# Placing SBUF tiles at chosen column offsets inside padded, line-rounded slots

A Trainium2 kernel in Tile, reviewed for correctness before it was run.

## The reference

~~~python
import math
import jax, jax.numpy as jnp
from jax import lax
import numpy as np
D_MODEL = 1024
BATCH = 1
SEQ = 256
DEPTH = 2
N_A = DEPTH // 2
N_B = DEPTH - N_A
H_A = 16
NOPE_A = 64
ROPE_A = 32
V_A = 64
Q_LORA = 768
KV_LORA = 256
WIDTH_A = H_A * V_A
QBLOCK = 128
H_B = 16
HD_B = 64
WIDTH_B = H_B * HD_B
MOBA_BLOCK = 256
MOBA_TOPK = 3
QCHUNK = 8
THETA = 10000.0
LN_EPS = 1e-5
RMS_EPS = 1e-6
ALPHA = (2 * DEPTH) ** 0.25
BETA = (8 * DEPTH) ** (-0.25)
kernel_name = "yoco_mla_moba_gated_deepnorm"
def rope_tables(seq, dim):
    inv = THETA ** (-jnp.arange(0, dim, 2, dtype=jnp.float32) / dim)
    ang = jnp.arange(seq, dtype=jnp.float32)[:, None] * inv[None, :]
    ang = jnp.concatenate([ang, ang], axis=-1)
    return jnp.cos(ang), jnp.sin(ang)
def apply_rope(x, cos, sin):
    x1, x2 = jnp.split(x, 2, axis=-1)
    rot = jnp.concatenate([-x2, x1], axis=-1)
    return (x * cos + rot * sin).astype(x.dtype)
def layer_norm(x, g, b):
    xf = x.astype(jnp.float32)
    mu = jnp.mean(xf, axis=-1, keepdims=True)
    var = jnp.mean(jnp.square(xf - mu), axis=-1, keepdims=True)
    return ((xf - mu) * lax.rsqrt(var + LN_EPS) * g + b).astype(x.dtype)
def rms_norm(x, g):
    xf = x.astype(jnp.float32)
    return (xf * lax.rsqrt(jnp.mean(jnp.square(xf), axis=-1, keepdims=True) + RMS_EPS) * g).astype(x.dtype)
def mla_mixer(x, w_in, q_norm, kv_norm, w_uq, w_ukv, w_o, cos, sin):
    B, S, _ = x.shape
    h = x @ w_in
    c_q, c_kv, k_rope, gate = jnp.split(h, [Q_LORA, Q_LORA + KV_LORA, Q_LORA + KV_LORA + ROPE_A], axis=-1)
    q = (rms_norm(c_q, q_norm) @ w_uq).reshape(B, S, H_A, NOPE_A + ROPE_A)
    q_nope = q[..., :NOPE_A]
    q_rope = apply_rope(q[..., NOPE_A:], cos[None, :, None, :], sin[None, :, None, :])
    kv = (rms_norm(c_kv, kv_norm) @ w_ukv).reshape(B, S, H_A, NOPE_A + V_A)
    k_nope, v = kv[..., :NOPE_A], kv[..., NOPE_A:]
    k_rope = apply_rope(k_rope, cos[None], sin[None])
    scale = (NOPE_A + ROPE_A) ** -0.5
    outs = []
    for i in range(S // QBLOCK):
        q0, kend = i * QBLOCK, (i + 1) * QBLOCK
        s = (jnp.einsum('bqhd,bkhd->bhqk', q_nope[:, q0:kend], k_nope[:, :kend])
             + jnp.einsum('bqhr,bkr->bhqk', q_rope[:, q0:kend], k_rope[:, :kend])).astype(jnp.float32) * scale
        q_pos = q0 + jnp.arange(QBLOCK)
        mask = jnp.arange(kend)[None, :] <= q_pos[:, None]
        p = jax.nn.softmax(jnp.where(mask, s, -jnp.inf), axis=-1).astype(v.dtype)
        outs.append(jnp.einsum('bhqk,bkhd->bqhd', p, v[:, :kend]))
    o = jnp.concatenate(outs, axis=1).reshape(B, S, WIDTH_A)
    return (o * jax.nn.silu(gate)) @ w_o
def moba_shared_kv(x, w_kv, cos, sin):
    B, S, _ = x.shape
    kv = x @ w_kv
    k = kv[..., :WIDTH_B].reshape(B, S, H_B, HD_B)
    v = kv[..., WIDTH_B:].reshape(B, S, H_B, HD_B)
    k = apply_rope(k, cos[None, :, None, :], sin[None, :, None, :])
    nb = -(-S // MOBA_BLOCK)
    pad = nb * MOBA_BLOCK - S
    k = jnp.pad(k, ((0, 0), (0, pad), (0, 0), (0, 0)))
    v = jnp.pad(v, ((0, 0), (0, pad), (0, 0), (0, 0)))
    k_blocks = k.reshape(B, nb, MOBA_BLOCK, H_B, HD_B).transpose(0, 3, 1, 2, 4)
    v_blocks = v.reshape(B, nb, MOBA_BLOCK, H_B, HD_B).transpose(0, 3, 1, 2, 4)
    cnt = jnp.clip(S - jnp.arange(nb) * MOBA_BLOCK, 1, MOBA_BLOCK).astype(jnp.float32)
    k_mean = (jnp.sum(k_blocks.astype(jnp.float32), axis=3) / cnt[:, None]).astype(k.dtype)
    return k_blocks, v_blocks, k_mean
def moba_mixer(x, k_blocks, v_blocks, k_mean, w_in, w_o, cos, sin):
    B, S, _ = x.shape
    nb = k_blocks.shape[2]
    h = x @ w_in
    q, gate = h[..., :WIDTH_B], h[..., WIDTH_B:]
    q = apply_rope(q.reshape(B, S, H_B, HD_B), cos[None, :, None, :], sin[None, :, None, :])
    q = q.transpose(0, 2, 1, 3)
    gs = jnp.einsum('bhsd,bhnd->bhsn', q, k_mean).astype(jnp.float32)
    q_blk = jnp.arange(S) // MOBA_BLOCK
    past = jnp.arange(nb)[None, :] < q_blk[:, None]
    gs = jnp.where(past, gs, -jnp.inf)
    topk = min(MOBA_TOPK, nb)
    _, idx = lax.top_k(gs, topk)
    valid = idx < q_blk[:, None]
    n_chunks = S // QCHUNK
    q_c = q.reshape(B, H_B, n_chunks, QCHUNK, HD_B).transpose(2, 0, 1, 3, 4)
    idx_c = idx.reshape(B, H_B, n_chunks, QCHUNK, topk).transpose(2, 0, 1, 3, 4)
    valid_c = valid.reshape(B, H_B, n_chunks, QCHUNK, topk).transpose(2, 0, 1, 3, 4)
    starts = jnp.arange(n_chunks, dtype=jnp.int32) * QCHUNK
    b_ix = jnp.arange(B)[:, None, None, None]
    h_ix = jnp.arange(H_B)[None, :, None, None]
    scale = HD_B ** -0.5
    def attend(args):
        qq, ii, vv, start = args
        k_sel = k_blocks[b_ix, h_ix, ii]
        v_sel = v_blocks[b_ix, h_ix, ii]
        qb = start // MOBA_BLOCK
        k_own = lax.dynamic_index_in_dim(k_blocks, qb, axis=2, keepdims=False)
        v_own = lax.dynamic_index_in_dim(v_blocks, qb, axis=2, keepdims=False)
        s_sel = jnp.einsum('bhcd,bhctkd->bhctk', qq, k_sel).astype(jnp.float32) * scale
        s_sel = jnp.where(vv[..., None], s_sel, -jnp.inf).reshape(B, H_B, QCHUNK, topk * MOBA_BLOCK)
        s_own = jnp.einsum('bhcd,bhkd->bhck', qq, k_own).astype(jnp.float32) * scale
        k_pos = qb * MOBA_BLOCK + jnp.arange(MOBA_BLOCK)
        q_pos = start + jnp.arange(QCHUNK)
        s_own = jnp.where(k_pos[None, :] <= q_pos[:, None], s_own, -jnp.inf)
        p = jax.nn.softmax(jnp.concatenate([s_sel, s_own], axis=-1), axis=-1).astype(qq.dtype)
        p_sel = p[..., :topk * MOBA_BLOCK].reshape(B, H_B, QCHUNK, topk, MOBA_BLOCK)
        p_own = p[..., topk * MOBA_BLOCK:]
        return (jnp.einsum('bhctk,bhctkd->bhcd', p_sel, v_sel)
                + jnp.einsum('bhck,bhkd->bhcd', p_own, v_own))
    o = lax.map(attend, (q_c, idx_c, valid_c, starts))
    o = o.transpose(1, 0, 3, 2, 4).reshape(B, S, WIDTH_B)
    return (o * jax.nn.silu(gate)) @ w_o
def setup_inputs(seed: int = 0) -> dict:
    key = jax.random.key(seed)
    ks = jax.random.split(key, 14)
    def nrm(k, shape, fan_in, scale=1.0):
        return jax.random.normal(k, shape, jnp.float32) * (scale * fan_in ** -0.5)
    x = jax.random.normal(ks[0], (BATCH, SEQ, D_MODEL), jnp.float32)
    mla_w_in = nrm(ks[1], (N_A, D_MODEL, Q_LORA + KV_LORA + ROPE_A + WIDTH_A), D_MODEL)
    mla_q_norm = 1.0 + 0.02 * jax.random.normal(ks[2], (N_A, Q_LORA), jnp.float32)
    mla_kv_norm = 1.0 + 0.02 * jax.random.normal(ks[3], (N_A, KV_LORA), jnp.float32)
    mla_w_uq = nrm(ks[4], (N_A, Q_LORA, H_A * (NOPE_A + ROPE_A)), Q_LORA)
    mla_w_ukv = nrm(ks[5], (N_A, KV_LORA, H_A * (NOPE_A + V_A)), KV_LORA)
    mla_w_o = nrm(ks[6], (N_A, WIDTH_A, D_MODEL), WIDTH_A, BETA)
    moba_w_kv = nrm(ks[7], (D_MODEL, 2 * WIDTH_B), D_MODEL)
    moba_w_in = nrm(ks[8], (N_B, D_MODEL, 2 * WIDTH_B), D_MODEL)
    moba_w_o = nrm(ks[9], (N_B, WIDTH_B, D_MODEL), WIDTH_B, BETA)
    ln_g = 1.0 + 0.02 * jax.random.normal(ks[10], (DEPTH, D_MODEL), jnp.float32)
    ln_b = 0.02 * jax.random.normal(ks[11], (DEPTH, D_MODEL), jnp.float32)
    return {"x": x, "mla_w_in": mla_w_in, "mla_q_norm": mla_q_norm, "mla_kv_norm": mla_kv_norm,
            "mla_w_uq": mla_w_uq, "mla_w_ukv": mla_w_ukv, "mla_w_o": mla_w_o,
            "moba_w_kv": moba_w_kv, "moba_w_in": moba_w_in, "moba_w_o": moba_w_o,
            "ln_g": ln_g, "ln_b": ln_b}
def reference(x, mla_w_in, mla_q_norm, mla_kv_norm, mla_w_uq, mla_w_ukv, mla_w_o,
              moba_w_kv, moba_w_in, moba_w_o, ln_g, ln_b):
    S = x.shape[1]
    cos_a, sin_a = rope_tables(S, ROPE_A)
    cos_b, sin_b = rope_tables(S, HD_B)
    shared = None
    for layer in range(DEPTH):
        if layer < N_A:
            y = mla_mixer(x, mla_w_in[layer], mla_q_norm[layer], mla_kv_norm[layer],
                          mla_w_uq[layer], mla_w_ukv[layer], mla_w_o[layer], cos_a, sin_a)
        else:
            if shared is None:
                shared = moba_shared_kv(x, moba_w_kv, cos_b, sin_b)
            j = layer - N_A
            y = moba_mixer(x, shared[0], shared[1], shared[2], moba_w_in[j], moba_w_o[j], cos_b, sin_b)
        x = layer_norm(ALPHA * x + y, ln_g[layer], ln_b[layer])
    return x
_drawn_inputs = setup_inputs
def setup_inputs(seed=0):
    import zlib
    import numpy as np
    out = dict(_drawn_inputs(seed))
    spreads = {}
    factors = {'mla_q_norm': 8.0, 'mla_kv_norm': 8.0}
    for name, (base, spread) in spreads.items():
        noise = np.random.default_rng([zlib.crc32(name.encode()), seed]).standard_normal(out[name].shape)
        drawn = base * np.exp(spread * noise) if base else spread * noise
        out[name] = __import__('jax').numpy.asarray(drawn.astype(out[name].dtype))
    for name, factor in factors.items():
        out[name] = (out[name] * factor).astype(out[name].dtype)
    return out
~~~

## The kernel before

This version passed the check below.

~~~python
import numpy as np
import concourse.bass as bass
import concourse.tile as tile
from concourse import mybir
from concourse._compat import with_exitstack
F32 = mybir.dt.float32
F32R = mybir.dt.float32r
BF16 = mybir.dt.bfloat16
AF = mybir.ActivationFunctionType
ALU = mybir.AluOpType
P = 128
D = 1024
S = 256
H = 16
THETA = 10000.0
LN_EPS = 1e-5
RMS_EPS = 1e-6
ALPHA = (2 * 2) ** 0.25
SCALE_A = 96.0 ** -0.5
SCALE_B = 64.0 ** -0.5
NEG = -1.0e30
SWAP = [(i + 16) % 32 for i in range(32)]
GATES_FIRST = 2
RAW_BUFS = 5
HL_BUFS = 6
G_BUFS = 5
LAG = 8
PSUM_BUFS = {"s": 2, "pt": 2, "pv": 1, "proj": 3}
POOL = {
    ('gm', 'a'): (3, 4, 5,),
    ('gm', 'b'): (0, 1, 2, 4, 5, 6,),
    ('nm', 'a'): (2, 4, 5, 6,),
    ('nm', 'b'): (3, 4, 5, 6,),
    ('oa', 'a'): (0, 1, 4, 6, 7,),
    ('oa', 'b'): (4, 6,),
    ('og', 'a'): (0, 1, 2, 3,),
    ('og', 'b'): (0, 3, 5, 6,),
    ('ql',): (1,),
    ('qr',): (0,),
    ('rb',): ((0, 1), (1, 0), (2, 0), (2, 1), (3, 1),),
    ('rl',): ((0, 0), (0, 1), (1, 0), (1, 1), (2, 0), (2, 1), (3, 1),),
}
POOL = {h + (i if isinstance(i, tuple) else (i,)) for h, v in POOL.items() for i in v}
W_I = 1000.0
HOLD_F = 0.2
MARGIN = 400
HEAT = 12
PAIR = 1.1
PLAIN = 2
LATE = 2000
def on(*key):
    return "pool" if key in POOL else "dve"
class Val:
    def __init__(self, pool, shape, dtype, tag, bufs):
        self.pool, self.shape, self.dtype, self.tag, self.bufs = pool, shape, dtype, tag, bufs
        self.t = None
        self.bank = tag in PSUM_BUFS
        self.log = []
        self.ops = []
    def tile(self):
        if self.t is None:
            self.t = self.pool.tile(self.shape, self.dtype, tag=self.tag, name=self.tag, bufs=self.bufs)
        return self.t
    def at(self, key):
        return View(self, key, ())
    def __getitem__(self, i):
        return View(self, None, (lambda a: a[i],))
    def rearrange(self, *a, **k):
        return View(self, None, ()).rearrange(*a, **k)
    def bc(self, shape):
        return View(self, None, ()).bc(shape)
class View:
    def __init__(self, val, key, steps):
        self.val, self.key, self.steps = val, key, steps
    def _add(self, fn):
        return View(self.val, self.key, self.steps + (fn,))
    def at(self, key):
        return View(self.val, key, self.steps)
    def __getitem__(self, i):
        return self._add(lambda a: a[i])
    def rearrange(self, *x, **k):
        return self._add(lambda a: a.rearrange(*x, **k))
    def bc(self, shape):
        return self._add(lambda a: a.to_broadcast(shape))
    def f32(self):
        return self._add(lambda a: a.bitcast(F32))
    def ap(self):
        a = self.val.tile()
        for s in self.steps:
            a = s(a)
        return a
def A(x):
    if isinstance(x, View):
        return x.ap()
    return x.tile() if isinstance(x, Val) else x
class Op:
    __slots__ = ("eng", "dur", "fn", "preds", "succs", "n", "prio", "left", "ready", "end", "size", "lock", "start", "k", "late")
LAT = {"pe": 200, "act": 135, "dve": 132, "pool": 82, "sp": 0}
class Schedule:
    def __init__(self):
        self.ops = []
        self.tags = {}
    def val(self, pool, shape, dtype, tag, bufs=1):
        v = Val(pool, shape, dtype, tag, bufs)
        self.tags.setdefault((id(pool), tag), []).append(v)
        return v
    def op(self, eng, dur, fn, r, w, size=0, lock=False, k=1):
        o = Op()
        o.eng, o.dur, o.fn, o.n, o.size = eng, dur, fn, len(self.ops), size
        o.preds, o.succs = {}, []
        o.lock, o.k, o.late = lock or eng == "pool", k, 0
        for lst, wr in ((r, False), (w, True)):
            for x in lst:
                if isinstance(x, Val):
                    x = View(x, None, ())
                if not isinstance(x, View):
                    continue
                v, k = x.val, x.key
                keep = []
                for e in v.log:
                    hit = e[0] is None or k is None or e[0] == k
                    clash = v.bank and e[1].eng != eng
                    if (clash or hit and (wr or e[2])) and e[1] is not o:
                        o.preds[e[1].n] = True
                        if wr and not v.bank and (k is None or e[0] == k):
                            continue
                    keep.append(e)
                keep.append((k, o, wr))
                v.log = keep
                if not v.ops or v.ops[-1] is not o:
                    v.ops.append(o)
        self.ops.append(o)
        return o
    def lat(self, a, b):
        if a.eng == b.eng:
            return 0 if a.eng in ("pe", "sp") else 60
        return LAT[a.eng] + {"pool": 40, "pe": MARGIN}.get(b.eng, 0)
    def order(self):
        ops = self.ops
        for o in ops:
            for p in o.preds:
                ops[p].succs.append(o)
        extra = {}
        for vals in self.tags.values():
            b = vals[0].bufs
            for i in range(len(vals) - b):
                if vals[i].ops and vals[i + b].ops:
                    for a in vals[i].ops[-2:]:
                        if a.n < vals[i + b].ops[0].n:
                            extra.setdefault(a.n, []).append(vals[i + b].ops[0])
        total = len(ops)
        bl = [0.0] * total
        for o in reversed(ops):
            m = 0.0
            for s in o.succs:
                m = max(m, bl[s.n] + self.lat(o, s))
            for s in extra.get(o.n, ()):
                m = max(m, bl[s.n])
            bl[o.n] = m + o.dur + (2000 + o.size / 360 if o.eng == "sp" else 0)
            o.prio = bl[o.n] - W_I * o.n
        for o in ops:
            o.left, o.ready = len(o.preds), 0.0
        free = {e: 0.0 for e in ("pe", "act", "dve", "pool", "sp")}
        avail = {e: [] for e in free}
        done, born = {}, set()
        nexts = {k: 0 for k in self.tags}
        users = {}
        for vals in self.tags.values():
            for v in vals:
                users[id(v)] = len(v.ops)
        vend = {}
        for o in ops:
            if o.left == 0:
                avail[o.eng].append(o)
        dma, warm, port = 0.0, 3400.0, (0.0, None)
        out = []
        while len(out) < total:
            best = None
            for e, lst in avail.items():
                fe = free[e]
                c, t0 = [], None
                for o in lst:
                    t, ok, new = max(fe, o.ready), True, {}
                    if o.lock and port[1] != e:
                        t = max(t, port[0])
                    for v in self.touch[o.n]:
                        if id(v) in born:
                            continue
                        k = (id(v.pool), v.tag)
                        i = nexts[k] + new.get(k, 0)
                        if self.tags[k][i] is not v:
                            ok = False
                            break
                        new[k] = i + 1 - nexts[k]
                        i -= v.bufs
                        if i >= 0:
                            z = done.get(id(self.tags[k][i]))
                            if z is None:
                                ok = False
                                break
                            t = max(t, z)
                    if ok:
                        c.append((t, o))
                        if t0 is None or t < t0:
                            t0 = t
                if not c:
                    continue
                pick = None
                for t, o in c:
                    if t <= t0 and (pick is None or (o.prio, -o.n) > (pick[1].prio, -pick[1].n)):
                        pick = (t, o)
                end = pick[0] + pick[1].dur
                for t, o in c:
                    if t < end and o.prio > pick[1].prio + 1 and t - pick[0] < HOLD_F * pick[1].dur:
                        pick = (t, o)
                asked = max(fe, pick[1].ready)
                if best is None or (pick[0], asked) < best[:2]:
                    best = (pick[0], asked, pick[1])
            t, _, o = best
            e = o.eng
            avail[e].remove(o)
            for v in self.touch[o.n]:
                if id(v) not in born:
                    born.add(id(v))
                    nexts[id(v.pool), v.tag] += 1
            dur = o.dur
            if e == "pe" and warm > 0:
                dur += min(dur, warm)
                warm -= dur
            free[e] = t + dur
            o.end = t + dur
            if o.lock:
                port = (t + dur, e)
            if e == "sp":
                x = max(t + 1100, dma)
                dma = x + o.size / 330.0
                o.end = dma + 1300 + o.late
            for s in o.succs:
                s.left -= 1
                s.ready = max(s.ready, o.end + self.lat(o, s))
                if s.left == 0:
                    avail[s.eng].append(s)
            for v in self.touch[o.n]:
                users[id(v)] -= 1
                vend[id(v)] = max(vend.get(id(v), 0.0), o.end)
                if users[id(v)] == 0:
                    done[id(v)] = vend[id(v)] + 100
            out.append(o)
        return out
    def emit(self):
        self.touch = [[] for _ in self.ops]
        for vals in self.tags.values():
            for v in vals:
                for o in v.ops:
                    self.touch[o.n].append(v)
        self.out = self.order()
        for o in self.out:
            o.fn()
PLAN_B = [[('r', 0), ('r', 1)],
          [('g', 0), ('r', 2), ('r', 3)],
          [('r', 4), ('g', 1)],
          [('r', 5), ('r', 6), ('g', 2)],
          [('g', 3)],
          [('r', 7), ('g', 4)],
          [('g', 5)],
          [('g', 6)],
          [('g', 7)]]
PLAN_A = [[('k', 2), ('g', 2)],
          [('g', 3), ('k', 3)],
          [],
          [('k', 4), ('g', 4), ('k', 5), ('g', 5)],
          [('g', 6), ('k', 6)],
          [('k', 7)],
          [],
          [('g', 7)]]
def _order():
    o = [("g1", k) for k in range(8)] + [("kr", 0)]
    o += [("ga", c) for c in range(GATES_FIRST)]
    o += [("qr", c) for c in range(4)] + [("kq", 0), ("kq", 1), ("uv", 0), ("uv", 1)]
    for step in PLAN_A:
        o += [("ga" if nm == "g" else "kq", i) for nm, i in step]
    o += [("oa", k) for k in range(8)] + [("vb", k) for k in range(8)]
    for step in PLAN_B:
        for nm, i in step:
            o += [("gb", i)] if nm == "g" else [("qb", i), ("kb", i)]
    o += [("ob", k) for k in range(8)]
    return o
ORDER = _order()
@with_exitstack
def trunk(ctx, tc, W0, xtok, W, gq, gkv, lng, lnb, cosa, sina, coska, sinka, cosb, sinb, maskd, identd, out):
    nc = tc.nc
    PS = bass.MemoryType.PSUM
    cp = ctx.enter_context(tc.tile_pool(name="cp", bufs=1))
    wp = ctx.enter_context(tc.tile_pool(name="wp", bufs=1))
    tp = ctx.enter_context(tc.tile_pool(name="tp", bufs=2))
    pp = ctx.enter_context(tc.tile_pool(name="pp", bufs=2, space=PS))
    ctx.enter_context(tc.manual_schedule())
    sc = Schedule()
    def C(shape, tag, dtype=F32):
        return sc.val(cp, shape, dtype, tag)
    def T(shape, tag, bufs=2, dtype=F32):
        return sc.val(tp, shape, dtype, tag, bufs)
    def bank(tag):
        return sc.val(pp, [P, 512], F32, tag, PSUM_BUFS[tag])
    def is_ps(x):
        return isinstance(x, (View, Val)) and (x.val if isinstance(x, View) else x).pool is pp
    def dma(o, i, size, part=False, r=None, late=0):
        sc.op("sp", 650 if part else 525, lambda: nc.sync.dma_start(A(o), A(i)), [i] if r is None else r, [o], size).late = late
    def act(o, i, n, func=AF.Copy, scale=1.0, bias=0.0, accum=None):
        dur = (n + (61 if is_ps(i) else 112)) / 1.2
        dur += 93 * (accum is not None) + 93 * isinstance(scale, (View, Val)) + 93 * isinstance(bias, (View, Val))
        def go():
            if func is AF.Copy:
                nc.scalar.copy(A(o), A(i))
            elif accum is None:
                nc.scalar.activation(A(o), A(i), func, bias=A(bias), scale=A(scale))
            else:
                nc.scalar.activation(A(o), A(i), func, bias=A(bias), scale=A(scale), accum_out=A(accum))
        sc.op("act", dur, go, [i, scale, bias], [o] + ([accum] if accum is not None else []))
    def tt(o, a, b, op, n, eng="dve"):
        dur = (n + 66) / 0.96 if eng == "dve" else 900 if op is ALU.pow else 165 + 2.13 * n
        e = nc.vector if eng == "dve" else nc.gpsimd
        sc.op(eng, dur, lambda: e.tensor_tensor(A(o), A(a), A(b), op=op), [a, b], [o], lock=not (is_ps(a) or is_ps(b)))
    def stt(o, a, s, b, op0, op1, n):
        dur = (n + 66) / 0.96 + 60 * isinstance(s, (View, Val))
        sc.op("dve", dur, lambda: nc.vector.scalar_tensor_tensor(A(o), A(a), A(s), A(b), op0=op0, op1=op1), [a, s, b], [o],
              lock=not (is_ps(a) or is_ps(b)))
    def ts(o, a, s1, s2, op0, op1, n, eng):
        e = nc.vector if eng == "dve" else nc.gpsimd
        dur = 130 + 0.52 * n if eng == "dve" else 220 + 0.91 * n
        if s2 is None:
            fn = lambda: e.tensor_scalar(A(o), A(a), A(s1), None, op0=op0)
        else:
            fn = lambda: e.tensor_scalar(A(o), A(a), A(s1), s2, op0=op0, op1=op1)
        sc.op(eng, dur, fn, [a, s1], [o], lock=not is_ps(a) and n > 8)
    def mms(calls, o, r, dur):
        def go():
            for (out_, lt, rh, st, sp_) in calls:
                nc.tensor.matmul(A(out_), A(lt), A(rh), start=st, stop=sp_, skip_group_check=True)
        sc.op("pe", dur, go, r, o if isinstance(o, list) else [o], k=len(calls))
    def mm_cost(n):
        return max(109, 3 + 0.449 * n)
    def passes(o, ah, al, bh, bl, start, stop, n, r=None):
        mms([(o, ah, bh, start, False), (o, ah, bl, False, False), (o, al, bh, False, stop)],
            o, [ah, al, bh, bl], 3 * mm_cost(n))
    def transposes(o, pairs, r):
        def go():
            for (x, y) in pairs:
                nc.tensor.transpose(A(x), A(y), A(ident))
        sc.op("pe", 109 * len(pairs), go, r + [ident], [o], k=len(pairs))
    def split(h, l, src, n, scale=None, eng="dve"):
        if scale is None:
            act(h, src, n)
            tt(l, src, h.f32(), ALU.subtract, n, eng)
        else:
            act(h, src, n, AF.Identity, scale=scale)
            stt(l, src, scale, h.f32(), ALU.mult, ALU.subtract, n)
    xh, xl = C([P, 8, S], "x_h", F32R), C([P, 8, S], "x_l", F32R)
    U = {name: u for u, name in enumerate(ORDER)}
    hls = {}
    extra = {}
    state = {"raw": 0, "hl": 0}
    raws = {}
    def load_raw():
        u = state["raw"]
        n = {"qr": 768, "kr": 512}.get(ORDER[u][0], 1024)
        r = sc.val(wp, [P, 1280], F32, "raw", RAW_BUFS)
        if u < 8:
            for c0, c1 in ((0, 512), (512, 1280)) if u < PLAIN else ((0, 1280),):
                dma(r[:, c0:c1].at(c0), W0[u, :, c0:c1], (c1 - c0) * 512, late=LATE * (u > 0))
            split(xh[:, u, :].at(u), xl[:, u, :].at(u), r[:, 0:S].at(0), S)
        else:
            dma(r[:, 0:n].at(0), W[u - 8, :, 0:n], n * 512)
        raws[u] = r
        state["raw"] += 1
    def weights(name, k):
        u = U[name, k]
        while state["hl"] <= u:
            v = state["hl"]
            if v not in raws:
                load_raw()
            nm, kk = ORDER[v]
            n = {"qr": 768, "kr": 512}.get(nm, 1024)
            if nm == "kr":
                hl = sc.val(wp, [P, 1024], F32R, "wh", HL_BUFS).rearrange("p (a b c) -> p a b c", b=2, c=64)
                r = raws.pop(v)[:, 0:n].rearrange("p (a c) -> p a c", c=64)
                split(hl[:, :, 0, :].at(0), hl[:, :, 1, :].at(1), r, n)
                hls[v] = hl.rearrange("p a b c -> p a (b c)")
                state["hl"] += 1
                continue
            if nm in ("oa", "vb", "ob") and kk >= 6:
                if kk == 6:
                    extra["h"] = C([P, 2, 1024], "x_h", F32R)
                    extra["l"] = C([P, 2, 1024], "x_l", F32R)
                h, l = extra["h"][:, kk - 6].at(kk), extra["l"][:, kk - 6].at(kk)
            else:
                h = sc.val(wp, [P, 1024], F32R, "wh", HL_BUFS)[:, :]
                l = sc.val(wp, [P, 1024], F32R, "wl", HL_BUFS)[:, :]
            r = raws.pop(v)
            parts = [(c, c + S) for c in range(S, n, S)] if v < PLAIN else [(0, n)]
            for c0, c1 in parts:
                cs, rs = slice(c0, c1), slice(c0 + S * (v < 8), c1 + S * (v < 8))
                split(h[:, cs].at((kk, c0)), l[:, cs].at((kk, c0)), r[:, rs].at(512 if v < PLAIN else 0), c1 - c0, eng=on("w", nm, kk))
            hls[v] = (h, l, kk, v < PLAIN)
            state["hl"] += 1
        return hls[u]
    def wsl(w, c0, c1):
        h, l, kk, early = w
        key = (kk, c0 // S * S if early else 0)
        return h[:, c0:c1].at(key), l[:, c0:c1].at(key)
    def const(src, shape, name, rows=None):
        t = C(shape, name)
        dma(t if rows is None else t[rows], src, shape[-1] * 4 * shape[0])
        return t
    junk = C([P, S], "junk", BF16)
    sc.op("dve", 80, lambda: nc.vector.memset(A(junk), 0.0), [], [junk])
    heat = bank("pv")
    for i in range(HEAT):
        mms([(heat[:, :S], junk[:, :P], junk, True, True)], heat, [junk], 108)
    first_raws = []
    for k in range(PLAIN):
        load_raw()
        first_raws.append(raws[k])
        weights("g1", k)
    ones, eps_r, mhalf = C([P, 1], "ones"), C([P, 1], "eps"), C([P, 1], "mhalf")
    for t, val in ((ones, 1.0), (eps_r, RMS_EPS), (mhalf, -0.5)):
        sc.op("dve", 60, lambda t=t, val=val: nc.vector.memset(A(t), val), [], [t])
    def xs(k):
        return xh[:, k, :].at(k), xl[:, k, :].at(k)
    def chunk(o, w, c0, rhs, ks):
        for i, k in enumerate(ks):
            ah, al = rhs(k)
            h, l = wsl(w, c0 + i * P, c0 + (i + 1) * P)
            passes(o, h, l, ah, al, i == 0, i == len(ks) - 1, S)
    def token_products(name, nk, lhs, tags, lag, done, last=None):
        banks = [None, None]
        n1 = nk * (3 if last else 1)
        for i in range(max(nk, n1 + lag)):
            for tok in range(2):
                j = i - lag * tok
                if not 0 <= j < (n1 if tok else nk):
                    continue
                if j == 0:
                    banks[tok] = [bank(t) for t in tags[tok]]
                k = j % nk
                w = weights(name, k)
                parts = ((0, 512), (512, 1024))
                if tok and last:
                    parts = (((0, 512), (512, 768), (768, 1024))[j // nk],)
                for c0, c1 in parts:
                    h, l = wsl(w, c0, c1)
                    ah, al = lhs(k, tok)
                    o = banks[tok][j // nk if tok and last else c0 // 512][:, 0:c1 - c0]
                    passes(o, ah, al, h, l, k == 0, k == nk - 1, c1 - c0)
                if tok and last:
                    if k == nk - 1:
                        last(o, c0, c1)
                elif j == nk - 1:
                    done(tok, banks[tok])
    g1 = [bank("s"), bank("s"), bank("pt"), bank("pt")]
    ch, cl = C([P, 8, S], "act_h", F32R), C([P, 8, S], "act_l", F32R)
    def ckv(k):
        return ch[:, k, :].at(k), cl[:, k, :].at(k)
    def cq(k):
        return ch[:, 2 + k, :].at(2 + k), cl[:, 2 + k, :].at(2 + k)
    for k in range(8):
        w = weights("g1", k)
        a, b = xs(k)
        for c in range(8):
            o = g1[c // 2][:, (c % 2) * S:(c % 2) * S + S]
            if k < PLAIN and c < 2:
                u, v = first_raws[k][:, S + c * P:S + (c + 1) * P].at(0), first_raws[k][:, 0:S].at(0)
                mms([(o, u, v, k == 0 and c == 0, False)], o, [u, v], 436)
                continue
            h, l = wsl(w, c * P, (c + 1) * P)
            if k < PLAIN:
                mms([(o, h, a, k == 0 and c % 2 == 0, False), (o, h, b, False, False)], o, [h, a, b], 2 * mm_cost(S))
                if c % 2:
                    for i in (1, 0):
                        l = wsl(w, (c - i) * P, (c - i + 1) * P)[1]
                        o = g1[c // 2][:, (1 - i) * S:(1 - i) * S + S]
                        mms([(o, l, a, False, False)], o, [l, a], mm_cost(S))
                continue
            passes(o, h, l, a, b, k == 0 and c % 2 == 0, k == 7, S)
        if k == 4:
            gqs = const(gq, [P, 6], "gqs")
            gkvs = const(gkv, [P, 2], "gkvs")
            ident = const(identd, [P, P], "ident")
        if k == 6:
            kas = C([P, 2, S], "lng")
            dma(kas[64:128, 0, :], coska, 64 * 1024)
            dma(kas[64:128, 1, :], sinka, 64 * 1024)
        if k == 7:
            cosas = const(cosa, [P, S], "cosas")
            sinas = const(sina, [P, S], "sinas")
    def square(b):
        sq = T([P, 512], "t512")
        act(sq, g1[b], 512, AF.Square)
        return sq
    def row_power(sq, n, name):
        ss = bank("proj")
        for t in range(2):
            mms([(ss[:, t:t + 1], sq[:, t * P:t * P + P], ones, True, True)], ss, [sq, ones], 215)
        r = C([P, 2], name)
        act(r, ss[:, 0:2], 2, AF.Identity, scale=1.0 / n, bias=eps_r)
        tt(r, r, mhalf.bc([P, 2]), ALU.pow, 230, "pool")
        return r
    kvsq = square(0)
    for j in range(6):
        b, c = 1 + j // 2, j % 2
        h, l = cq(j)
        split(h, l, g1[b][:, c * S:(c + 1) * S], S, scale=gqs[:, j:j + 1])
    tt(kvsq[:, 0:S], kvsq[:, 0:S], kvsq[:, S:], ALU.add, S)
    rk = row_power(kvsq, 256, "rk")
    kr_ps = bank("pv")
    wkr = weights("kr", 0)
    for k in range(8):
        a, b = xs(k)
        mms([(kr_ps[:, :S], wkr[:, k, :], a, k == 0, False), (kr_ps[:, :S], wkr[:, k, :], b, False, k == 7)],
            kr_ps, [wkr, a, b], 218)
    rbp = bank("proj")
    for t in range(2):
        mms([(rbp[:, t * P:(t + 1) * P], rk[:, t:t + 1].bc([P, P]), ident, True, True)], rbp, [rk, ident], 325)
    rb = C([P, S], "lnb")
    act(rb, rbp[:, :S], S)
    for c in range(2):
        t = T([P, S], "t256")
        stt(t, g1[0][:, c * S:(c + 1) * S], gkvs[:, c:c + 1], rb, ALU.mult, ALU.mult, S)
        h, l = ckv(c)
        split(h, l, t, S)
    Gs = {}
    def gate(name, j, rhs):
        ps = bank("proj")
        chunk(ps[:, :S], weights(name, j), 0, rhs, range(8))
        t = T([P, S], "t256")
        act(t, ps[:, :S], S, AF.Tanh, scale=0.5)
        g = T([P, S], "G", G_BUFS)
        stt(g, t, 1.0, ps[:, :S], ALU.add, ALU.mult, S)
        Gs[j] = g
    for j in range(GATES_FIRST):
        gate("ga", j, xs)
    qsq = C([P, 512], "lnb")
    for b in range(1, 4):
        sq = square(b)
        if b == 1:
            first = sq
        else:
            tt(qsq, first if b == 2 else qsq, sq, ALU.add, 512, "pool")
    KQ = [C([P, 4, 2, S], "kq%d" % s) for s in range(2)]
    NOPE, ROPE = (slice(0, 64), slice(64, 128)), (slice(64, 128), slice(0, 64))
    for s in range(2):
        sc.op("pool", 1000, lambda s=s: nc.gpsimd.memset(A(KQ[s][ROPE[s], :, 0, :]), 0.0), [], [KQ[s].at(("k", b)) for b in range(4)])
    t2, t1 = T([P, S], "t256"), T([P, S], "t256")
    act(t2[64:128, :], kr_ps[0:64, :S], S)
    tt(t1[64:128, :], kr_ps[64:128, :S], t2[64:128, :], ALU.add, S)
    tt(t2[64:96, :], t1[96:128, :], kas[96:128, 1, :], ALU.mult, S)
    tt(t1[64:96, :], t1[64:96, :], kas[64:96, 0, :], ALU.mult, S)
    tt(t1[64:96, :], t1[64:96, :], t2[64:96, :], ALU.add, S)
    for v in range(2):
        for s in range(2):
            o = KQ[s][ROPE[s].start + 32 * v:ROPE[s].start + 32 * v + 32, v:4:2, 0, :]
            sc.op("act", 520, lambda o=o, t1=t1: nc.scalar.copy(A(o), A(t1[64:96, None, :].bc([32, 2, S]))), [t1],
                  [o.at(("k", v)), o.at(("k", v + 2))])
    QR = []
    for g in range(2):
        ps = bank("proj")
        for ab in range(2):
            chunk(ps[:, ab * S:(ab + 1) * S], weights("qr", 2 * g + ab), 0, cq, range(6))
        p3 = ps.rearrange("p (a b) -> p a b", b=S)
        t1, t2 = T([P, 2, S], "t512"), T([P, 2, S], "t512b")
        tt(t1, p3, cosas[:, None, :].bc([P, 2, S]), ALU.mult, 512)
        sc.op("dve", 650, lambda t2=t2, p3=p3: nc.vector.stream_shuffle(A(t2), A(p3), SWAP), [p3], [t2])
        tt(t2, t2, sinas[:, None, :].bc([P, 2, S]), ALU.mult, 512, on("ql", g))
        QR.append((t1, t2))
    def rope_queries(p):
        for s in range(2):
            o, (x, y) = KQ[s][ROPE[s], p % 4:p % 4 + 2, 1, :], (t[ROPE[s], p % 4 // 2, None, :].bc([64, 2, S]) for t in QR[p // 4])
            sc.op("dve", 600, lambda o=o, x=x, y=y: nc.vector.tensor_tensor(A(o), A(x), A(y), op=ALU.add), [x, y],
                  [o.at(("r", p % 4)), o.at(("r", p % 4 + 1))], lock=True)
    def kq_mla(p):
        if p % 2 == 0:
            rope_queries(p)
        w = weights("kq", p)
        ps = bank("proj")
        chunk(ps[:, :S], w, 0, ckv, range(2))
        chunk(ps[:, S:], w, 2 * P, cq, range(6))
        o, i = zip(*((KQ[s][NOPE[s], p % 4].at(("n", p % 4)), ps[NOPE[s]].rearrange("p (a b) -> p a b", b=S)) for s in range(2)))
        act(o[0], i[0], 512)
        sc.op("dve", 600, lambda: nc.vector.tensor_copy(A(o[1]), A(i[1])), [i[1]], [o[1]])
    def scores(la, p, heads, keys, scale):
        es, banks = [], [bank("s"), bank("s")]
        if la == "a":
            for ps, (q, k), kk in zip(banks, heads, keys):
                mms([(ps[:, 0:S], q[:, P:S].at(None), k.at(None), True, True),
                     (ps[:, S:S + P], q[:, 0:P].at(None), k[:, 0:P].at(None), True, True)], ps, kk, 642)
        else:
            for (late, early), kk, ps in zip(heads, keys, banks):
                o = ps[:, 0:S]
                mms([(o, q[:, P:S].at(None), k.at(None), i == 0, i == len(late) - 1) for i, (q, k) in enumerate(late)],
                    o, kk, 118 * len(late))
                mms([(ps[:, S:S + n], q[:, 0:P].at(None), k.at(None), i == 0, i == len(early) - 1)
                     for i, (q, k, n) in enumerate(early)], ps, kk, 118 * len(early))
        for ps in banks:
            e = T([P, 384], "e", 3)
            st = T([P, 6], "st", 4)
            if la == "b":
                tt(e[:, S:].at(1), ps[:, 384:512], masks[:, P:], ALU.add, P)
            for b, (o0, n) in enumerate(((0, S), (S, P))):
                cs = slice(o0, o0 + n)
                msk = masks[:, b * P:] if la == "a" or b == 0 else e[:, cs].at(1)
                def ttr(e=e, ps=ps, st=st, b=b, cs=cs, msk=msk):
                    nc.vector.tensor_tensor_reduce(
                        A(e[:, cs]), A(ps[:, cs]), A(msk), scale=A(scale[b]), scalar=3.0e38,
                        op0=ALU.add, op1=ALU.min, accum_out=A(st[:, b:b + 1]))
                sc.op("dve", (n + 66) / 0.96 + 70, ttr, [ps, msk, scale[b]], [e.at(b), st.at(b)])
                act(e[:, cs].at(b), e[:, cs].at(b), n, AF.Exp, scale=-1.0, bias=st[:, b:b + 1].at(b), accum=st[:, 2 + b:3 + b].at(b))
            sc.op("dve", 80, lambda st=st: nc.vector.reciprocal(A(st[:, 4:6]), A(st[:, 2:4])), [st], [st.at(2)])
            for b, (o0, n) in enumerate(((0, S), (S, P))):
                cs = slice(o0, o0 + n)
                ts(e[:, cs].at(b), e[:, cs].at(b), st[:, 4 + b:5 + b].at(2), 0.5, ALU.mult, ALU.mult, n, on("nm", la, p))
            es.append(e)
        return es
    def transp(es):
        r = []
        for e in es:
            pt = bank("pt")
            transposes(pt, [(pt[:, i * P:(i + 1) * P], e[:, c0:c0 + P]) for i, c0 in enumerate((S, 0, P))], [e])
            t = T([P, 384], "pt", 6)
            act(t, pt[:, :384], 384)
            r.append(t)
        return r
    def values(la, ps_, pts, Vt, ogh, ogl):
        ps, calls, used = bank("pv"), [], []
        for j, p in enumerate(ps_):
            for t in range(2):
                for s in range(2):
                    v = Vt[:, t, 2 * p + s, :].at((t, (2 * p + s) // 8))
                    calls.append((ps[64 * s:64 * s + 64, j * S + t * P:j * S + S], v, pts[j][s][:, t * S:S + t * P], t == 0, t == 1))
                    used += [v, pts[j][s]]
        mms(calls, ps, used, 250 + 642 * len(ps_))
        for j, p in enumerate(ps_):
            oa = T([P, S], "oa")
            tt(oa, ps[:, j * S:(j + 1) * S], Gs.pop(p), ALU.mult, S)
            split(ogh[:, p, :].at(p), ogl[:, p, :].at(p), oa, S, eng=on("og", la, p))
    def value_evac(Vt, banks, tok):
        for hf in range(2):
            src = banks[hf].rearrange("p (a b) -> p a b", b=64)
            act(Vt[:, tok, 8 * hf:8 * hf + 8, :].at((tok, hf)), src, 512)
    def attention(la, heads, fill, scale, Vt, ogh, ogl):
        done = []
        for i in range(8):
            hd, keys = heads(i)
            es = scores(la, i, hd, keys, scale)
            fill(i)
            if len(done) == 2:
                values(la, (i - 2, i - 1), done, Vt, ogh, ogl)
                done = []
            done.append(transp(es))
        values(la, (6, 7), done, Vt, ogh, ogl)
    def heads_mla(p):
        b = p % 4
        return [(KQ[s][:, b, 1], KQ[s][:, b, 0]) for s in range(2)], [[KQ[s].at((x, b)) for x in "nrk"] for s in range(2)]
    tt(qsq[:, 0:S], qsq[:, 0:S], qsq[:, S:], ALU.add, S, "pool")
    sca = row_power(qsq, 768, "sca")
    ts(sca, sca, -SCALE_A, None, ALU.mult, None, 2, "pool")
    masks = const(maskd, [P, S], "masks")
    ogh, ogl = C([P, 8, S], "big_h", F32R), C([P, 8, S], "big_l", F32R)
    kq_mla(0)
    kq_mla(1)
    V = C([P, 2, H, 64], "V")
    def lhs_kv(k, tok):
        return tuple(t[:, k, tok * P:(tok + 1) * P].at(k) for t in (ch, cl))
    token_products("uv", 2, lhs_kv, (("proj", "proj"), ("proj", "proj")), 2, lambda tok, bk: value_evac(V, bk, tok))
    def fill_a(step):
        for nm, i in PLAN_A[step]:
            if nm == "k":
                kq_mla(i)
            else:
                gate("ga", i, xs)
    attention("a", heads_mla, fill_a, [sca[:, 1:2], sca[:, 0:1]], V, ogh, ogl)
    def load_ln(layer):
        gb, bb = C([P, D], "lng"), C([P, D], "lnb")
        dma(gb, lng[layer:layer + 1, :].to_broadcast([P, D]), 4096 * P)
        dma(bb, lnb[layer:layer + 1, :].to_broadcast([P, D]), 4096 * P)
        return gb, bb
    def layer_norm(banks, res, z, gb, bb):
        st, mv = T([P, 2, 6], "bst"), T([P, 4], "mv")
        cols = [slice(0, 512), slice(512, 1024)]
        for hf, cs in enumerate(cols):
            stt(z[:, cs].at(hf), res[:, cs].at(hf if res is z else None), ALPHA, banks[hf], ALU.mult, ALU.add, 512)
            sc.op("dve", 600, lambda hf=hf, cs=cs: nc.vector.bn_stats(A(st[:, hf, :]), A(z[:, cs])), [z.at(hf)], [st.at(hf)])
        sc.op("dve", 80, lambda: nc.vector.bn_aggr(A(mv[:, 0:2]), A(st)), [st], [mv.at(0)])
        ts(mv[:, 2:3].at(1), mv[:, 1:2].at(0), LN_EPS, None, ALU.add, None, 1, "dve")
        tt(mv[:, 3:4].at(2), mv[:, 2:3].at(1), mhalf, ALU.pow, 150, "pool")
        for hf, cs in enumerate(cols):
            stt(z[:, cs].at(hf), z[:, cs].at(hf), mv[:, 0:1].at(0), gb[:, cs], ALU.subtract, ALU.mult, 512)
        for hf, cs in enumerate(cols):
            stt(z[:, cs].at(hf), z[:, cs].at(hf), mv[:, 3:4].at(2), bb[:, cs], ALU.mult, ALU.add, 512)
    def lhs_of(th, tl):
        return lambda k, tok: tuple(t[:, k, tok * P:(tok + 1) * P].at(k) for t in (th, tl))
    x1h, x1l = C([P, 8, S], "act_h", F32R), C([P, 8, S], "act_l", F32R)
    gb, bb = load_ln(0)
    x1 = [C([P, D], "m%d" % t) for t in range(2)]
    def finish_a(tok, bk):
        xt = sc.val(wp, [P, 1280], F32, "raw", RAW_BUFS)[:, 0:D]
        dma(xt, xtok[:, tok, :], 4096 * P)
        layer_norm(bk, xt, x1[tok], gb, bb)
        for q in range(2):
            pt = bank("pt")
            transposes(pt, [(pt[:, i * P:(i + 1) * P], x1[tok][:, (4 * q + i) * P:(4 * q + i + 1) * P]) for i in range(4)],
                       [x1[tok].at(q)])
            src = pt.rearrange("p (a b) -> p a b", b=P)
            key = (q, tok)
            cs = slice(tok * P, (tok + 1) * P)
            split(x1h[:, 4 * q:4 * q + 4, cs].at(key), x1l[:, 4 * q:4 * q + 4, cs].at(key), src, 512)
    def lhs_x1(k, tok):
        return tuple(t[:, k, tok * P:(tok + 1) * P].at((k // 4, tok)) for t in (x1h, x1l))
    def x1s(k):
        return x1h[:, k, :], x1l[:, k, :]
    token_products("oa", 8, lhs_of(ogh, ogl), (("proj", "proj"), ("s", "s")), LAG, finish_a)
    VB = C([P, 2, H, 64], "V")
    token_products("vb", 8, lhs_x1, (("proj", "proj"), ("pv", "proj")), LAG, lambda tok, bk: value_evac(VB, bk, tok))
    gb, bb = load_ln(1)
    cosbs = const(cosb, [P, S], "cosbs")
    sinbs = const(sinb, [P, S], "sinbs")
    half, moves = {}, []
    HT = [C([P, 2, 4, S], t, F32R) for t in ("kq0", "kq1", "x_l")]
    for t in HT:
        sc.op("pool", 600, lambda t=t: nc.gpsimd.memset(A(t[64:128, :, 2, :].f32()), 0.0), [], [t.at("z")])
    def rope_moba(c):
        g, u = c // 2, c % 2
        ps = bank("proj")
        chunk(ps[:, :S], weights("qb", c), 0, x1s, range(8))
        chunk(ps[:, S:], weights("kb", c), 0, x1s, range(8))
        p3 = ps.rearrange("p (a b) -> p a b", b=S)
        tc_, ts_ = T([P, 2, S], "t512"), T([P, 2, S], "t512b")
        tt(tc_, p3, cosbs[:, None, :].bc([P, 2, S]), ALU.mult, 512)
        tt(ts_, p3, sinbs[:, None, :].bc([P, 2, S]), ALU.mult, 512)
        if u == 0:
            half[g] = (tc_, ts_)
            return
        ac, as_ = half.pop(g)
        tt(ac, ac, ts_, ALU.subtract, 512, on("rb", g, 0))
        tt(tc_, tc_, as_, ALU.add, 512, on("rb", g, 1))
        R = C([P, 2, 4, S], "x_h", F32R)
        for v, t in ((0, ac), (1, tc_)):
            split(R[:, v, 1:3, :].at((v, 0)), R[:, v, 0:4:3, :].at((v, 1)), t, 512, eng=on("rl", g, v))
        moves.extend((2 * g + j, R, 64 * j) for j in range(2))
    def move_heads(step):
        while moves and moves[0][0] - 3 <= step:
            p, R, base = moves.pop(0)
            hd = HT[p % 3]
            for s in range(2):
                r0 = base + 32 * s
                for v in range(2):
                    dma(hd[32 * v:32 * v + 32, s, 0:3, :].at((s, v, 0)).f32(), R[r0:r0 + 32, v, 1:4, :].at(None).f32(), 98304, True)
                    dma(hd[64 + 32 * v:96 + 32 * v, s, 0:2, :].at((s, v, 1)).f32(), R[r0:r0 + 32, v, 0:4:2, :].at(None).f32(), 65536, True)
    def heads_moba(p):
        hd = HT[p % 3]
        keys = [[hd.at((s, v, w)) for v in range(2) for w in range(2)] + [hd.at("z")] for s in range(2)]
        return [([(hd[:, s, 0, :], hd[:, s, 1, :]), (hd[:, s, 0, :], hd[:, s, 2, :])], [(hd[:, s, 0, :], hd[:, s, 1:3, 0:P], S)])
                for s in range(2)], keys
    ogh2, ogl2 = C([P, 8, S], "big_h", F32R), C([P, 8, S], "big_l", F32R)
    def fill_b(step):
        for nm, i in PLAN_B[step + 1]:
            if nm == "r":
                rope_moba(i)
            else:
                gate("gb", i, x1s)
            move_heads(step)
        move_heads(step)
    fill_b(-1)
    attention("b", heads_moba, fill_b, [-SCALE_B, -SCALE_B], VB, ogh2, ogl2)
    def finish_b(tok, bk):
        layer_norm(bk, x1[tok], x1[tok], gb, bb)
        for hf in range(2):
            cs = slice(512 * hf, 512 * hf + 512)
            dma(out[tok][:, cs], x1[tok][:, cs].at(hf), 2048 * P)
    st4, mv4 = C([P, 4, 6], "bst4"), C([P, 4], "mv4")
    def last_b(o, c0, c1):
        z = x1[1]
        stt(z[:, c0:c1].at(c0), z[:, c0:c1].at(None), ALPHA, o, ALU.mult, ALU.add, c1 - c0)
        for q in range(c0 // S, c1 // S):
            sc.op("dve", 340, lambda q=q: nc.vector.bn_stats(A(st4[:, q, :]), A(z[:, q * S:q * S + S])), [z.at(c0)], [st4.at(q)])
        if c0 == 0:
            ts(st4[:, 0, 2:3].at(0), st4[:, 0, 2:3].at(0), D * LN_EPS, None, ALU.add, None, 1, "dve")
        if c1 < D:
            return
        sc.op("dve", 80, lambda: nc.vector.bn_aggr(A(mv4[:, 0:2]), A(st4)), [st4], [mv4.at(0)])
        tt(mv4[:, 2:3].at(1), mv4[:, 1:2].at(0), mhalf, ALU.pow, 5, "pool")
        y = C([P, 2, D], "act_h")[:, 0]
        def step(a, b, one):
            zi, yo = z[:, a:b].at(max(k for k in (0, 512, 768) if k <= a)), y[:, a:b].at(a // S)
            if one:
                stt(yo, zi, mv4[:, 0:1].at(0), gb[:, a:b], ALU.subtract, ALU.mult, b - a)
            else:
                stt(yo, yo, mv4[:, 2:3].at(1), bb[:, a:b], ALU.mult, ALU.add, b - a)
        for q in range(3):
            step(q * S, q * S + S, True)
        for q in range(2):
            step(q * S, q * S + S, False)
        dma(out[1][:, 0:512], y[:, 0:512], 2048 * P, r=[y.at(0), y.at(1)])
        step(768, 1024, True)
        for q in (2, 3):
            step(q * S, q * S + S, False)
            dma(out[1][:, q * S:q * S + S], y[:, q * S:q * S + S], 1024 * P, r=[y.at(q)])
    token_products("ob", 8, lhs_of(ogh2, ogl2), (("proj", "proj"), ("s", "s", "proj")), LAG, finish_b, last_b)
    sc.emit()
def _tables(dim):
    inv = (np.float32(THETA) ** (-np.arange(0, dim, 2, dtype=np.float32) / np.float32(dim))).astype(np.float32)
    ang = np.arange(S, dtype=np.float32)[:, None] * inv[None, :]
    return np.cos(ang).astype(np.float32).T, np.sin(ang).astype(np.float32).T
def _units(a):
    w_in = a["mla_w_in"][0]
    uq = a["mla_w_uq"][0].reshape(768, H, 96)
    ukv = a["mla_w_ukv"][0].reshape(256, H, 128)
    wkv, win = a["moba_w_kv"], a["moba_w_in"][0]
    def feat(w):
        k = w.shape[0] // P
        return w.reshape(k, P, w.shape[1]).transpose(1, 0, 2).reshape(P, -1)
    g1 = np.concatenate([w_in[:, 768:1024], w_in[:, :768]], axis=1)
    kr = w_in[:, 1024:1056]
    kr = np.concatenate([kr, kr[:, 16:], kr[:, :16]], axis=1)
    gate = w_in[:, 1056:]
    uv = ukv[:, :, 64:].reshape(256, 1024)
    woa, wob, wv = a["mla_w_o"][0], a["moba_w_o"][0], wkv[:, 1024:]
    def rows(w, k):
        return w[k * P:(k + 1) * P]
    def cols(w, c):
        return feat(w[:, c * P:(c + 1) * P])
    def halves(w, c):
        g, u = divmod(c, 2)
        w = w[:, :1024].reshape(1024, H, 2, 32)[:, 4 * g:4 * g + 4, u]
        return feat(w.reshape(1024, P))
    def unit(name, i):
        if name == "qr":
            r = feat(uq[:, [4 * i + 1, 4 * i + 3, 4 * i, 4 * i + 2], 64:].reshape(768, P))
            return np.concatenate([r, r[:, :256]], axis=1)
        if name == "kq":
            k = ukv[:, 2 * i:2 * i + 2, :64].reshape(256, P)
            q = uq[:, 2 * i:2 * i + 2, :64].reshape(768, P)
            return np.concatenate([feat(k), feat(q)], axis=1)
        return {
            "g1": lambda: rows(g1, i), "kr": lambda: np.tile(feat(kr), (1, 2)), "ga": lambda: cols(gate, i),
            "uv": lambda: rows(uv, i), "oa": lambda: rows(woa, i), "vb": lambda: rows(wv, i),
            "kb": lambda: halves(wkv, i), "qb": lambda: halves(win, i),
            "gb": lambda: cols(win, 8 + i), "ob": lambda: rows(wob, i),
        }[name]()
    units = [unit(n, i) for n, i in ORDER]
    return np.ascontiguousarray(np.stack(units))
def kernel(**inputs):
    import concourse.bacc as bacc
    from concourse.bass_utils import run_bass_kernel_spmd
    a = {k: np.asarray(v) for k, v in inputs.items()}
    x = a["x"][0]
    ca, sa = _tables(32)
    cb, sb = _tables(64)
    units = _units(a)
    tri = np.where(np.arange(P)[None, :] <= np.arange(P)[:, None], 0.0, NEG).astype(np.float32)
    arrays = {
        "W0": np.concatenate([x.T.reshape(8, P, S), units[:8]], axis=2),
        "xtok": x.reshape(2, P, D).transpose(1, 0, 2),
        "W": units[8:],
        "gq": a["mla_q_norm"][0].reshape(6, P).T,
        "gkv": a["mla_kv_norm"][0].reshape(2, P).T,
        "lng": a["ln_g"],
        "lnb": a["ln_b"],
        "cosa": np.tile(ca, (8, 1)),
        "sina": np.tile(np.concatenate([-sa, sa]), (4, 1)),
        "coska": np.concatenate([ca, ca, ca, ca], axis=0),
        "sinka": np.concatenate([-sa, sa, -sa, sa], axis=0),
        "cosb": np.tile(cb, (4, 1)),
        "sinb": np.tile(sb, (4, 1)),
        "mask": np.concatenate([np.zeros((P, P), np.float32), tri], axis=1),
        "ident": np.eye(P, dtype=np.float32),
    }
    arrays = {k: np.ascontiguousarray(v, dtype=np.float32) for k, v in arrays.items()}
    nc = bacc.Bacc("TRN2", target_bir_lowering=False, num_devices=1)
    args = [nc.dram_tensor("in_" + k, v.shape, F32, kind="ExternalInput").ap() for k, v in arrays.items()]
    args.append(nc.dram_tensor("out_0", (2, P, D), F32, kind="ExternalOutput").ap())
    with tile.TileContext(nc) as tc:
        trunk(tc, *args)
    r = run_bass_kernel_spmd(nc, [{"in_" + k: v for k, v in arrays.items()}], core_ids=[0])
    return r.results[0]["out_0"].reshape(1, S, D)
~~~

## The change

The change controls where SBUF operands start within their slots. Each SBUF tile outside the bank tags is allocated flat, as `[P, room]` with `room` a multiple of 128 bytes, and is viewed back in its old shape. The tags in `SHIFT` get one spare line, so activation operands can start `AT_ACT` elements in and weight operands `AT_W[nm]` elements in. The arithmetic, the order of operations and the buffer counts are meant to stay as they were.

~~~diff
--- before.py
+++ after.py
@@ -45,22 +45,33 @@
 HOLD_F = 0.2
 MARGIN = 400
 HEAT = 12
 PAIR = 1.1
+AT_ACT, AT_W = 8, {"g1": 24, "ga": 24, "qr": 10, "kq": 10, "qb": 10, "kb": 10, "gb": 10, "uv": 8, "oa": 8, "vb": 8, "ob": 8}
+SHIFT = ("x_h", "x_l", "act_h", "act_l", "big_h", "big_l", "wh", "wl")
 PLAIN = 2
 LATE = 2000
 def on(*key):
     return "pool" if key in POOL else "dve"
 class Val:
-    def __init__(self, pool, shape, dtype, tag, bufs):
-        self.pool, self.shape, self.dtype, self.tag, self.bufs = pool, shape, dtype, tag, bufs
+    def __init__(self, pool, shape, dtype, tag, bufs, at=0):
+        self.pool, self.shape, self.dtype, self.tag, self.bufs, self.at0 = pool, shape, dtype, tag, bufs, at
         self.t = None
         self.bank = tag in PSUM_BUFS
         self.log = []
         self.ops = []
     def tile(self):
         if self.t is None:
-            self.t = self.pool.tile(self.shape, self.dtype, tag=self.tag, name=self.tag, bufs=self.bufs)
+            if self.bank:
+                self.t = self.pool.tile(self.shape, self.dtype, tag=self.tag, name=self.tag, bufs=self.bufs)
+            else:
+                n, line = int(np.prod(self.shape[1:])), 64 if self.dtype is BF16 else 32
+                room = -(-n // line) * line + line * (self.tag in SHIFT)
+                t = self.pool.tile([P, room], self.dtype, tag=self.tag, name=self.tag, bufs=self.bufs)[:, self.at0:self.at0 + n]
+                if len(self.shape) > 2:
+                    names = "abc"[:len(self.shape) - 1]
+                    t = t.rearrange("p (%s) -> p %s" % (" ".join(names), " ".join(names)), **dict(zip(names[1:], self.shape[2:])))
+                self.t = t
         return self.t
     def at(self, key):
         return View(self, key, ())
     def __getitem__(self, i):
@@ -99,10 +110,10 @@
 class Schedule:
     def __init__(self):
         self.ops = []
         self.tags = {}
-    def val(self, pool, shape, dtype, tag, bufs=1):
-        v = Val(pool, shape, dtype, tag, bufs)
+    def val(self, pool, shape, dtype, tag, bufs=1, at=0):
+        v = Val(pool, shape, dtype, tag, bufs, at)
         self.tags.setdefault((id(pool), tag), []).append(v)
         return v
     def op(self, eng, dur, fn, r, w, size=0, lock=False, k=1):
         o = Op()
@@ -295,10 +306,10 @@
     tp = ctx.enter_context(tc.tile_pool(name="tp", bufs=2))
     pp = ctx.enter_context(tc.tile_pool(name="pp", bufs=2, space=PS))
     ctx.enter_context(tc.manual_schedule())
     sc = Schedule()
-    def C(shape, tag, dtype=F32):
-        return sc.val(cp, shape, dtype, tag)
+    def C(shape, tag, dtype=F32, at=0):
+        return sc.val(cp, shape, dtype, tag, at=at)
     def T(shape, tag, bufs=2, dtype=F32):
         return sc.val(tp, shape, dtype, tag, bufs)
     def bank(tag):
         return sc.val(pp, [P, 512], F32, tag, PSUM_BUFS[tag])
@@ -389,14 +400,14 @@
                 state["hl"] += 1
                 continue
             if nm in ("oa", "vb", "ob") and kk >= 6:
                 if kk == 6:
-                    extra["h"] = C([P, 2, 1024], "x_h", F32R)
-                    extra["l"] = C([P, 2, 1024], "x_l", F32R)
+                    extra["h"] = C([P, 2, 1024], "x_h", F32R, AT_W[nm])
+                    extra["l"] = C([P, 2, 1024], "x_l", F32R, AT_W[nm])
                 h, l = extra["h"][:, kk - 6].at(kk), extra["l"][:, kk - 6].at(kk)
             else:
-                h = sc.val(wp, [P, 1024], F32R, "wh", HL_BUFS)[:, :]
-                l = sc.val(wp, [P, 1024], F32R, "wl", HL_BUFS)[:, :]
+                h = sc.val(wp, [P, 1024], F32R, "wh", HL_BUFS, AT_W[nm])[:, :]
+                l = sc.val(wp, [P, 1024], F32R, "wl", HL_BUFS, AT_W[nm])[:, :]
             r = raws.pop(v)
             parts = [(c, c + S) for c in range(S, n, S)] if v < PLAIN else [(0, n)]
             for c0, c1 in parts:
                 cs, rs = slice(c0, c1), slice(c0 + S * (v < 8), c1 + S * (v < 8))
@@ -457,9 +468,9 @@
                         last(o, c0, c1)
                 elif j == nk - 1:
                     done(tok, banks[tok])
     g1 = [bank("s"), bank("s"), bank("pt"), bank("pt")]
-    ch, cl = C([P, 8, S], "act_h", F32R), C([P, 8, S], "act_l", F32R)
+    ch, cl = C([P, 8, S], "act_h", F32R, AT_ACT), C([P, 8, S], "act_l", F32R, AT_ACT)
     def ckv(k):
         return ch[:, k, :].at(k), cl[:, k, :].at(k)
     def cq(k):
         return ch[:, 2 + k, :].at(2 + k), cl[:, 2 + k, :].at(2 + k)
@@ -663,9 +674,9 @@
     tt(qsq[:, 0:S], qsq[:, 0:S], qsq[:, S:], ALU.add, S, "pool")
     sca = row_power(qsq, 768, "sca")
     ts(sca, sca, -SCALE_A, None, ALU.mult, None, 2, "pool")
     masks = const(maskd, [P, S], "masks")
-    ogh, ogl = C([P, 8, S], "big_h", F32R), C([P, 8, S], "big_l", F32R)
+    ogh, ogl = C([P, 8, S], "big_h", F32R, AT_ACT), C([P, 8, S], "big_l", F32R, AT_ACT)
     kq_mla(0)
     kq_mla(1)
     V = C([P, 2, H, 64], "V")
     def lhs_kv(k, tok):
@@ -697,9 +708,9 @@
         for hf, cs in enumerate(cols):
             stt(z[:, cs].at(hf), z[:, cs].at(hf), mv[:, 3:4].at(2), bb[:, cs], ALU.mult, ALU.add, 512)
     def lhs_of(th, tl):
         return lambda k, tok: tuple(t[:, k, tok * P:(tok + 1) * P].at(k) for t in (th, tl))
-    x1h, x1l = C([P, 8, S], "act_h", F32R), C([P, 8, S], "act_l", F32R)
+    x1h, x1l = C([P, 8, S], "act_h", F32R, AT_ACT), C([P, 8, S], "act_l", F32R, AT_ACT)
     gb, bb = load_ln(0)
     x1 = [C([P, D], "m%d" % t) for t in range(2)]
     def finish_a(tok, bk):
         xt = sc.val(wp, [P, 1280], F32, "raw", RAW_BUFS)[:, 0:D]
@@ -759,9 +770,9 @@
         hd = HT[p % 3]
         keys = [[hd.at((s, v, w)) for v in range(2) for w in range(2)] + [hd.at("z")] for s in range(2)]
         return [([(hd[:, s, 0, :], hd[:, s, 1, :]), (hd[:, s, 0, :], hd[:, s, 2, :])], [(hd[:, s, 0, :], hd[:, s, 1:3, 0:P], S)])
                 for s in range(2)], keys
-    ogh2, ogl2 = C([P, 8, S], "big_h", F32R), C([P, 8, S], "big_l", F32R)
+    ogh2, ogl2 = C([P, 8, S], "big_h", F32R, AT_ACT), C([P, 8, S], "big_l", F32R, AT_ACT)
     def fill_b(step):
         for nm, i in PLAN_B[step + 1]:
             if nm == "r":
                 rope_moba(i)
~~~

## The check

The check is the build for the chip, then a run in the instruction-level simulator with its race detector on. The run must end, and the outputs must be finite and agree with the reference within bounds. The ways it can end:

A. it passes
B. a data race: two accesses to the same memory (SBUF, PSUM or DRAM) that nothing orders, a PSUM bank conflict among them
C. a semaphore race: a wait that different increments can meet, or an increment or clear that is not ordered with a wait and can change what the wait sees
D. deadlock or hang: instructions wait on each other for ever, whether the build finds the cycle, the simulator stops, or the run times out
E. NaN or inf turns up in an output or on the way
F. wrong values: finite, but they differ from the reference by more than the check allows
G. a read of memory that was never written or still holds another tile's data, or an access out of bounds
H. the build refuses the kernel: no space, an operand or instruction that the hardware rules do not allow, or a check of the builder such as low-precision accumulation
I. the chip stops the program with an error

## The review, before the run

**Space.** Some slots grow, so the SBUF budget comes first. These are bytes per partition.
- `cp`: six shifted tags at 2080 × 4 = 8320 give 49920. `kq0`, `kq1` and `V` give 24576. `m0`, `m1`, `lng` and `lnb` give 16384. The five tables give 5120, `ident` and `junk` 1024, and nine small tags at 128 give 1152. The total is 98176.
- `wp`: `raw` is 5 × 5120 = 25600. `wh` and `wl` are 12 × 4224 = 50688. The total is 76288.
- `tp`: `t512` and `t512b` give 8192, `t256` 2048, `G` 5120, `e` 4608, `st` 512, `pt` 9216, `oa` 2048, `bst` and `mv` 512. The total is 32256.

The sum is 206720. The Trainium skill's SBUF page gives about 208 KiB usable on trn2, or 212992, which leaves about 6 KB. The version before needed roughly 203000, so a 192 KiB limit is already ruled out.

**Bounds of the shifted view.** The slice is `[:, self.at0:self.at0 + n]`.
- For `wh` and `wl`, the largest offset is 24, and 24 + 1024 = 1048 ≤ 1056.
- For `act_*`, `big_*` and the `extra` tiles in `x_h`/`x_l`, 8 + 2048 = 2056 ≤ 2080.
- Every value passed a nonzero `at` has a tag in `SHIFT`.
- `AT_W[nm]` has no `kr` key, but the `kr` branch allocates with the default 0 and reaches `continue` first. `g1`, `ga`, `qr`, `kq`, `uv`, `oa`, `vb`, `qb`, `kb`, `gb` and `ob` all have keys.

**Reshape.** For three dimensions the string is `p (a b) -> p a b` with `b=shape[2]`. For four it is `p (a b c) -> p a b c` with `b`, `c` from `shape[2:]`. No value has more. The result has the same inner strides as a tile of the original shape. The old `kr` path already split a flat `wh` tile into four dimensions, sliced it and merged it again, so views of this kind were already tracked and accepted.

**Tile replaced by a view.** `A(Val)` now returns a slice for SBUF values. Its uses are indexing, `None` axes, stepped slices such as `v:4:2`, `bitcast`, `rearrange` and `to_broadcast`. Most already ran on sliced views. The newer cases are stepped and `None` indexing on a view rather than directly on a tile, and `mhalf.bc([P, 2])`. These are the least certain builder calls.

**The tag `pt`.** It names both a PSUM tile and the SBUF tile `T([P, 384], "pt", 6)`. `self.bank` is true for both, so the SBUF one takes the unpadded branch. Its shape is unchanged and it has no offset, so this is harmless.

**Ordering and races.** `Schedule` never reads shapes or offsets. The logs, `touch`, priorities and emitted order are identical to the passing version. Waits still come from tile accesses in that order. Two values in one slot at different offsets, such as `x1h` at 8 and `y` at 0 in `act_h`, are separate tiles, so slot reuse waits for the first one's accessors. Any coarser overlap on the flat tiles adds waits only toward earlier instructions and cannot form a cycle.

**PSUM.** The bank branch is the old call. Bank counts, start flags and zero regions are untouched.

**Alignment.** Offsets are 8, 10 and 24 four-byte elements, or 32, 40 and 96 bytes. The skill's SBUF page requires a start at a multiple of the element size, which all meet. All are also multiples of 8 bytes. Partition starts do not move, so quadrant rules are unaffected.

**Uninitialised reads.** Padding and lead-in columns are never written. No view reaches them, because every access starts from the `n`-wide slice. A `[P, 1]` value such as `ones` is read as one column. `kas` is still read only in rows 64 to 127, which the two loads fill.

**Numerics.** The same operations on the same values run in the same order.

The place that deserves the least trust is `Val.tile`, both for the added space and for view operations that used to start from a tile.

Chances: A 93%, B 1%, C 0.5%, D 1%, E 0.5%, F 1%, G 1%, H 1.5%, I 0.5%.

Forecast: A.

## The result

The version passed the check. It also gave the right result on a Trainium2 chip.

## Why

The change moves where operands start inside a slot. It leaves alone which values share a slot, in what order, and with which arithmetic. The passing run fits that reading, and the bounds and the space can be checked by counting.

**Staying inside the slot.** `Val.tile` takes `[:, self.at0:self.at0 + n]` from a tile of `room` columns.
- For `wh` and `wl`, `n` is 1024 and `room` is 1056. The largest offset in `AT_W` is 24, so the slice ends at 1048.
- For 2048-column values in `act_*`, `big_*`, `x_h` and `x_l`, `room` is 2080 and the largest offset used is 8, ending at 2056.
- The spare line comes from `line * (self.tag in SHIFT)`. An offset above 32 on these sizes, or an offset on a four-byte tag outside both `SHIFT` and `PSUM_BUFS` whose `n` is a multiple of 32, would have asked for columns the tile does not have. How that would fail was not run.

**The key lookup.** `AT_W` has no `"kr"` entry. The `kr` branch in `weights` allocates its `wh` value without an offset and ends in `continue` before any `AT_W[nm]` is evaluated. Moving the lookup above that branch would raise a `KeyError` while the kernel is being traced (not run).

**The shape.** The flat slice is split by `rearrange` with `dict(zip(names[1:], self.shape[2:]))`, so `b` and `c` get the second and third free sizes and `a` is derived. For `[P, 2, 4, S]` that is b=4 and c=256, giving a=2. The inner strides match those of a tile allocated in that shape. Pairing the names with `self.shape[1:]` instead would give b=2 and c=4, and the view would not have the shape that the code indexes (not run).

**Ordering.** `Schedule.op` builds `preds` from `v.log`, keyed by value and by the `at` key. `order` reads durations, tags and `bufs`. None of them reads `at0` or the padded size, so the emitted order is the one that passed before. Values sharing a slot at different offsets remain separate tiles of one tag. For example, `x1h` starts 8 columns in and the later `y` in `act_h` starts at 0, and the slot must still pass from one tile to the next. Both pieces come from the same `self.pool.tile(...)` mechanism as before.

**Unwritten columns.** No tile writes its own lead-in or padding. Those bytes are either unwritten, which the simulator fills with NaN, or still hold an earlier tile of the slot, as `xh` at offset 0 leaves data under the lead-in of the later `extra` tile, and the simulator refuses such a read. Every access begins from the `n`-wide view, so none reaches them. Columns 0 to 255 of the first two weight pairs are also left unwritten, as before. The loop covers them with `first_raws` under `if k < PLAIN and c < 2`, and `wsl` indexes relative to the shifted view, so this exclusion still lines up.

**The two meanings of `pt`.** The tag is in `PSUM_BUFS`, so `self.bank` is true for the SBUF `pt` tiles too. They take the old allocation call in their old shape and have no offset, so nothing depends on which branch they take.

**Space.** The count is 206720 bytes per partition, 98176 in `cp`, 76288 in `wp` and 32256 in `tp`. The build accepted it. An extra line on each of the 18 shifted slots costs only 2304 bytes. Five spare lines on each of the ten `raw` and `G` slots as well, 6400 bytes, would have passed the 212992 that the review took as the limit (not run).

The evidence does not settle how much SBUF was really left, whether the builder's waits are the same one for one, or whether the new offsets change the run time.

## On a chip

The simulator pass by itself leaves open whether the hardware reads the moved starts as intended. The Trainium skill's SBUF page gives element alignment as the rule, but for SBUF its alignment measurements name VectorE and GpSimd reads and DMAs, not the TensorE operand reads or the ScalarE writes that these offsets also move. The chip run gave the right result, which closes this for the offsets used here.

## The review in hindsight

The forecast was right. The step that decided it was the pair of counts under "Bounds of the shifted view", 1048 against 1056 and 2056 against 2080, together with "`Schedule` never reads shapes or offsets". The first closed the out-of-bounds case. The second showed that the emitted order is unchanged, since the code that picks the order sees neither `at0` nor `room`; the waits themselves come from the builder, and for them the review relied on its tile tracking.

The review also followed the missing `kr` key to its `continue` rather than stopping at the suspicion, and noticed that the SBUF `pt` tag falls into the bank branch.

It placed least trust in `Val.tile`, for space and for view operations that once began from a tile. The build accepted both. One small weakness is that the earlier total, "roughly 203000", was stated without being itemised, though nothing in the verdict depended on its exact value.

## What to carry to other kernels

When a change shifts operands inside padded slots, compute offset plus length against the padded room for every tag that receives an offset, and check that every tag given an offset also receives the spare room. Then check that each table lookup covers every name that reaches it, and that a flat view is split with the sizes bound to the right dimensions. If the code that chooses order and slot sharing never reads the offset, the emitted order carries over from the version that passed. Still check space, alignment, whether any read reaches the padding, and whether the builder still tracks the accesses made through the new views.
